# Offsetting the counting semaphores of the attention output stores and of the streamed weight units so that in-loop waits start above zero

A Trainium2 kernel in raw Bass, reviewed for correctness before it was run.

## The reference

~~~python
import math
import jax, jax.numpy as jnp
from jax import lax
import numpy as np
D_MODEL = 1024
BATCH = 1
SEQ = 1024
DEPTH = 1
RET_HEADS = 4
RET_DK = 64
RET_DV = 128
RET_QK = RET_HEADS * RET_DK
RET_V = RET_HEADS * RET_DV
CHUNK = 128
FOX_HEADS = 8
FOX_DH = 64
FOX_W = FOX_HEADS * FOX_DH
Q_BLOCK = 128
D_FF = -(-8 * D_MODEL // (3 * 256)) * 256
ROPE_BASE = 10000.0
EPS = 1e-6
IN_SIZES = (RET_QK, RET_QK, RET_V, RET_V, FOX_W, FOX_W, FOX_W, FOX_HEADS, D_MODEL, D_MODEL)
IN_COLS = sum(IN_SIZES)
def rmsnorm(x, g):
    xf = x.astype(jnp.float32)
    y = xf * lax.rsqrt(jnp.mean(xf * xf, axis=-1, keepdims=True) + EPS)
    return (y * g.astype(jnp.float32)).astype(x.dtype)
def rotary(x, pos):
    half = x.shape[-1] // 2
    inv_freq = 1.0 / (ROPE_BASE ** (jnp.arange(half, dtype=jnp.float32) / half))
    ang = pos[:, None] * inv_freq[None, :]
    cos = jnp.cos(ang)[None, :, None, :]
    sin = jnp.sin(ang)[None, :, None, :]
    xf = x.astype(jnp.float32)
    x1, x2 = xf[..., :half], xf[..., half:]
    return jnp.concatenate([x1 * cos - x2 * sin, x1 * sin + x2 * cos], axis=-1)
def retention_chunkwise(q, k, v):
    B, S, H, dk = q.shape
    dv = v.shape[-1]
    n = S // CHUNK
    log_g = jnp.log1p(-(2.0 ** (-5.0 - jnp.arange(H, dtype=jnp.float32))))
    qc = q.astype(jnp.float32).reshape(B, n, CHUNK, H, dk)
    kc = k.astype(jnp.float32).reshape(B, n, CHUNK, H, dk)
    vc = v.astype(jnp.float32).reshape(B, n, CHUNK, H, dv)
    idx = jnp.arange(CHUNK, dtype=jnp.float32)
    diff = idx[:, None] - idx[None, :]
    decay = jnp.where(diff[None] >= 0, jnp.exp(jnp.maximum(diff, 0.0)[None] * log_g[:, None, None]), 0.0)
    scores = jnp.einsum('bnihd,bnjhd->bnhij', qc, kc) * decay[None, None]
    intra = jnp.einsum('bnhij,bnjhe->bnihe', scores, vc)
    zeta = jnp.exp((CHUNK - 1.0 - idx)[None, :] * log_g[:, None])
    chunk_kv = jnp.einsum('bnjhd,hj,bnjhe->bnhde', kc, zeta, vc)
    g_chunk = jnp.exp(CHUNK * log_g)[:, None, None]
    def step(r_prev, kv):
        return g_chunk * r_prev + kv, r_prev
    r0 = jnp.zeros((B, H, dk, dv), jnp.float32)
    _, states = lax.scan(step, r0, jnp.moveaxis(chunk_kv, 1, 0))
    states = jnp.moveaxis(states, 0, 1)
    xi = jnp.exp((idx + 1.0)[None, :] * log_g[:, None]).T
    inter = jnp.einsum('bnihd,bnhde->bnihe', qc, states) * xi[None, None, :, :, None]
    return (intra + inter).reshape(B, S, H, dv)
def forgetting_attention(q, k, v, log_f):
    B, S, H, d = q.shape
    nb = S // Q_BLOCK
    scale = 1.0 / math.sqrt(d)
    c = jnp.cumsum(log_f, axis=1).transpose(0, 2, 1)
    qh = q.transpose(0, 2, 1, 3)
    kh = k.transpose(0, 2, 1, 3)
    vh = v.transpose(0, 2, 1, 3)
    qb = qh.reshape(B, H, nb, Q_BLOCK, d).transpose(2, 0, 1, 3, 4)
    cb = c.reshape(B, H, nb, Q_BLOCK).transpose(2, 0, 1, 3)
    pos_k = jnp.arange(S)
    def block(args):
        i, q_blk, c_blk = args
        s = jnp.einsum('bhqd,bhkd->bhqk', q_blk, kh).astype(jnp.float32) * scale
        s = s + c_blk[..., None] - c[:, :, None, :]
        pos_q = i * Q_BLOCK + jnp.arange(Q_BLOCK)
        mask = pos_k[None, :] <= pos_q[:, None]
        s = jnp.where(mask[None, None], s, -jnp.inf)
        p = jax.nn.softmax(s, axis=-1)
        return jnp.einsum('bhqk,bhkd->bhqd', p.astype(vh.dtype), vh)
    out = lax.map(block, (jnp.arange(nb), qb, cb))
    return out.transpose(1, 2, 0, 3, 4).reshape(B, H, S, d).transpose(0, 2, 1, 3)
def split_cols(z):
    offs = np.cumsum(np.array(IN_SIZES))[:-1].tolist()
    return jnp.split(z, offs, axis=-1)
def first_inputs(seed: int = 0) -> dict:
    key = jax.random.key(seed)
    ks = jax.random.split(key, 16)
    f32 = jnp.float32
    nrm = lambda k, shp: jax.random.normal(k, shp, f32)
    L = DEPTH
    return {
        "x": nrm(ks[0], (BATCH, SEQ, D_MODEL)),
        "g_mix": 1.0 + 0.02 * nrm(ks[1], (L, D_MODEL)),
        "w_in": nrm(ks[2], (L, D_MODEL, IN_COLS)) * D_MODEL ** -0.5,
        "b_forget": 1.0 + 0.5 * nrm(ks[3], (L, FOX_HEADS)),
        "g_ret_norm": 1.0 + 0.02 * nrm(ks[4], (L, RET_V)),
        "w_ret_o": nrm(ks[5], (L, RET_V, D_MODEL)) * RET_V ** -0.5,
        "g_fox_q": 1.0 + 0.02 * nrm(ks[6], (L, FOX_DH)),
        "g_fox_k": 1.0 + 0.02 * nrm(ks[7], (L, FOX_DH)),
        "w_fox_o": nrm(ks[8], (L, FOX_W, D_MODEL)) * FOX_W ** -0.5,
        "w_out": nrm(ks[9], (L, D_MODEL, D_MODEL)) * D_MODEL ** -0.5,
        "g_ffn": 1.0 + 0.02 * nrm(ks[10], (L, D_MODEL)),
        "w_gate": nrm(ks[11], (L, D_MODEL, D_FF)) * D_MODEL ** -0.5,
        "w_up": nrm(ks[12], (L, D_MODEL, D_FF)) * D_MODEL ** -0.5,
        "w_down": nrm(ks[13], (L, D_FF, D_MODEL)) * D_FF ** -0.5,
    }
def first_block(x, g_mix, w_in, b_forget, g_ret_norm, w_ret_o, g_fox_q, g_fox_k, w_fox_o,
              w_out, g_ffn, w_gate, w_up, w_down):
    B, S, _ = x.shape
    pos = jnp.arange(S, dtype=jnp.float32)
    for l in range(DEPTH):
        h = rmsnorm(x, g_mix[l])
        z = h @ w_in[l]
        q_r, k_r, v_r, gt_r, q_f, k_f, v_f, f_f, a_r, a_f = split_cols(z)
        q_r = rotary(q_r.reshape(B, S, RET_HEADS, RET_DK), pos)
        k_r = rotary(k_r.reshape(B, S, RET_HEADS, RET_DK), pos) * (RET_DK ** -0.5)
        v_r = v_r.reshape(B, S, RET_HEADS, RET_DV)
        o_r = retention_chunkwise(q_r, k_r, v_r)
        mu = jnp.mean(o_r, axis=-1, keepdims=True)
        var = jnp.mean(jnp.square(o_r - mu), axis=-1, keepdims=True)
        o_r = ((o_r - mu) * lax.rsqrt(var + EPS)).reshape(B, S, RET_V) * g_ret_norm[l].astype(jnp.float32)
        o_r = (jax.nn.silu(gt_r.astype(jnp.float32)) * o_r).astype(x.dtype)
        y_r = o_r @ w_ret_o[l]
        q_f = rmsnorm(q_f.reshape(B, S, FOX_HEADS, FOX_DH), g_fox_q[l])
        k_f = rmsnorm(k_f.reshape(B, S, FOX_HEADS, FOX_DH), g_fox_k[l])
        v_f = v_f.reshape(B, S, FOX_HEADS, FOX_DH)
        log_f = jax.nn.log_sigmoid(f_f.astype(jnp.float32) + b_forget[l].astype(jnp.float32))
        o_f = forgetting_attention(q_f, k_f, v_f, log_f).reshape(B, S, FOX_W).astype(x.dtype)
        y_f = o_f @ w_fox_o[l]
        merged = (jax.nn.sigmoid(a_r.astype(jnp.float32)) * y_r.astype(jnp.float32)
                  + jax.nn.sigmoid(a_f.astype(jnp.float32)) * y_f.astype(jnp.float32)).astype(x.dtype)
        x = x + merged @ w_out[l]
        h2 = rmsnorm(x, g_ffn[l])
        ff = (jax.nn.silu(h2 @ w_gate[l]) * (h2 @ w_up[l])) @ w_down[l]
        x = x + ff
    return x
ROPE_THETA = 10000.0
RMS_EPS = 1e-6
NEG_INF = -1e30
MLA_HEADS = 8
MLA_Q_RANK = 256
MLA_KV_RANK = 128
MLA_NOPE_DIM = 64
MLA_ROPE_DIM = 32
MLA_V_DIM = 64
MLA_QK_DIM = MLA_NOPE_DIM + MLA_ROPE_DIM
MLA_WIDTH = MLA_HEADS * MLA_V_DIM
DIL_CONFIGS = ((128, 1), (512, 4), (2048, 16))
DIL_GROUPS = len(DIL_CONFIGS)
DIL_HEADS_PER_GROUP = 8
DIL_HEAD_DIM = 64
DIL_HEADS = DIL_GROUPS * DIL_HEADS_PER_GROUP
DIL_QKV_WIDTH = DIL_HEADS * DIL_HEAD_DIM
DIL_WIDTH = DIL_HEADS_PER_GROUP * DIL_HEAD_DIM
IN_SPLITS = (MLA_Q_RANK, MLA_KV_RANK, MLA_ROPE_DIM, MLA_WIDTH,
             DIL_QKV_WIDTH, DIL_QKV_WIDTH, DIL_QKV_WIDTH, DIL_WIDTH,
             D_MODEL, D_MODEL)
IN_WIDTH = sum(IN_SPLITS)
def rmsnorm_2(x, g):
    xf = x.astype(jnp.float32)
    xf = xf * lax.rsqrt(jnp.mean(xf * xf, axis=-1, keepdims=True) + RMS_EPS)
    return xf.astype(x.dtype) * g
def rope(t, positions):
    dim = t.shape[-1]
    inv_freq = ROPE_THETA ** (-jnp.arange(0, dim, 2, dtype=jnp.float32) / dim)
    ang = positions.astype(jnp.float32)[..., None] * inv_freq
    ang = jnp.concatenate([ang, ang], axis=-1)[:, :, None, :]
    cos, sin = jnp.cos(ang).astype(t.dtype), jnp.sin(ang).astype(t.dtype)
    t1, t2 = t[..., : dim // 2], t[..., dim // 2:]
    rot = jnp.concatenate([-t2, t1], axis=-1)
    return t * cos + rot * sin
def mla_attention(c_q, c_kv, k_rope, positions, q_norm_g, kv_norm_g, w_uq, w_ukv):
    B, S, _ = c_q.shape
    q = (rmsnorm_2(c_q, q_norm_g) @ w_uq).reshape(B, S, MLA_HEADS, MLA_QK_DIM)
    q = jnp.concatenate([q[..., :MLA_NOPE_DIM], rope(q[..., MLA_NOPE_DIM:], positions)], axis=-1)
    q = q * (MLA_QK_DIM ** -0.5)
    kv = (rmsnorm_2(c_kv, kv_norm_g) @ w_ukv).reshape(B, S, MLA_HEADS, MLA_NOPE_DIM + MLA_V_DIM)
    k_nope, v = kv[..., :MLA_NOPE_DIM], kv[..., MLA_NOPE_DIM:]
    k_pe = rope(k_rope[:, :, None, :], positions)
    k = jnp.concatenate([k_nope, jnp.broadcast_to(k_pe, (B, S, MLA_HEADS, MLA_ROPE_DIM))], axis=-1)
    n_blk = S // Q_BLOCK
    qb = q.reshape(B, n_blk, Q_BLOCK, MLA_HEADS, MLA_QK_DIM).transpose(1, 0, 2, 3, 4)
    def one_block(q_blk):
        s = jnp.einsum('bqhd,bkhd->bhqk', q_blk, k).astype(jnp.float32)
        p = jax.nn.softmax(s, axis=-1).astype(v.dtype)
        return jnp.einsum('bhqk,bkhd->bqhd', p, v)
    out = lax.map(one_block, qb)
    return out.transpose(1, 0, 2, 3, 4).reshape(B, S, MLA_WIDTH)
def dilated_group(q, k, v, dilation, side):
    B, S, H, D = q.shape
    L = S // dilation
    nb = -(-L // side)
    Lp = nb * side
    def to_sub(t):
        t = t.reshape(B, L, dilation, H, D).transpose(0, 2, 3, 1, 4)
        return jnp.pad(t, ((0, 0), (0, 0), (0, 0), (0, Lp - L), (0, 0)))
    def neighbourhood(t):
        tp = jnp.pad(t, ((0, 0), (0, 0), (0, 0), (side, side), (0, 0)))
        tb = tp.reshape(B, dilation, H, nb + 2, side, D)
        return jnp.concatenate([tb[:, :, :, :-2], tb[:, :, :, 1:-1], tb[:, :, :, 2:]], axis=4)
    qb = to_sub(q).reshape(B, dilation, H, nb, side, D)
    kb = neighbourhood(to_sub(k))
    vb = neighbourhood(to_sub(v))
    a = jnp.arange(side)[:, None]
    c = jnp.arange(3 * side)[None, :]
    key_pos = (jnp.arange(nb)[:, None, None] - 1) * side + c[None]
    valid = (c >= a)[None] & (c <= a + 2 * side)[None] & (key_pos >= 0) & (key_pos < L)
    s = jnp.einsum('brhnqd,brhnkd->brhnqk', qb, kb).astype(jnp.float32) * (D ** -0.5)
    s = jnp.where(valid, s, NEG_INF)
    m = jnp.max(s, axis=-1, keepdims=True)
    p = jnp.exp(s - m)
    den = jnp.sum(p, axis=-1)
    o = jnp.einsum('brhnqk,brhnkd->brhnqd', p.astype(v.dtype), vb).astype(jnp.float32) / den[..., None]
    lse = m[..., 0] + jnp.log(den)
    o = o.reshape(B, dilation, H, Lp, D)[:, :, :, :L].transpose(0, 3, 1, 2, 4).reshape(B, S, H, D)
    lse = lse.reshape(B, dilation, H, Lp)[:, :, :, :L].transpose(0, 3, 1, 2).reshape(B, S, H)
    return o, lse
def dilated_mixture(q, k, v, positions):
    B, S, _ = q.shape
    q = rope(q.reshape(B, S, DIL_HEADS, DIL_HEAD_DIM), positions)
    k = rope(k.reshape(B, S, DIL_HEADS, DIL_HEAD_DIM), positions)
    v = v.reshape(B, S, DIL_HEADS, DIL_HEAD_DIM)
    outs, lses = [], []
    for g, (window, dilation) in enumerate(DIL_CONFIGS):
        sl = slice(g * DIL_HEADS_PER_GROUP, (g + 1) * DIL_HEADS_PER_GROUP)
        o, lse = dilated_group(q[:, :, sl], k[:, :, sl], v[:, :, sl], dilation, window // (2 * dilation))
        outs.append(o)
        lses.append(lse)
    outs = jnp.stack(outs, axis=0)
    alpha = jax.nn.softmax(jnp.stack(lses, axis=0), axis=0)
    out = jnp.sum(alpha[..., None] * outs, axis=0)
    return out.reshape(B, S, DIL_WIDTH).astype(q.dtype)
def hybrid_layer(x, positions, attn_norm_g, w_in, b_gate, mla_q_norm_g, mla_kv_norm_g,
                 w_uq, w_ukv, w_o_mla, w_o_dil, w_out):
    h = rmsnorm_2(x, attn_norm_g)
    proj = h @ w_in
    split_points = [int(p) for p in np.cumsum(IN_SPLITS)[:-1]]
    (c_q, c_kv, k_rope, z_mla, q_dil, k_dil, v_dil, z_dil,
     g_mla, g_dil) = jnp.split(proj, split_points, axis=-1)
    a_out = mla_attention(c_q, c_kv, k_rope, positions, mla_q_norm_g, mla_kv_norm_g, w_uq, w_ukv)
    y_mla = (a_out * jax.nn.silu(z_mla)) @ w_o_mla
    d_out = dilated_mixture(q_dil, k_dil, v_dil, positions)
    y_dil = (d_out * jax.nn.silu(z_dil)) @ w_o_dil
    gate_mla = jax.nn.sigmoid(g_mla + b_gate[:D_MODEL])
    gate_dil = jax.nn.sigmoid(g_dil + b_gate[D_MODEL:])
    merged = gate_mla * y_mla + gate_dil * y_dil
    return x + merged @ w_out
def second_inputs(seed: int = 0) -> dict:
    key = jax.random.key(seed)
    ks = jax.random.split(key, 14)
    f32 = jnp.float32
    def normal(k, shape, fan_in):
        return jax.random.normal(k, shape, f32) * fan_in ** -0.5
    def gain(k, shape):
        return 1.0 + 0.02 * jax.random.normal(k, shape, f32)
    x = jax.random.normal(ks[0], (BATCH, SEQ, D_MODEL), f32)
    positions = jnp.broadcast_to(jnp.arange(SEQ, dtype=jnp.int32)[None, :], (BATCH, SEQ))
    return {
        "x": x,
        "positions": positions,
        "attn_norm_g": gain(ks[1], (DEPTH, D_MODEL)),
        "w_in": normal(ks[2], (DEPTH, D_MODEL, IN_WIDTH), D_MODEL),
        "b_gate": 0.02 * jax.random.normal(ks[3], (DEPTH, 2 * D_MODEL), f32),
        "mla_q_norm_g": gain(ks[4], (DEPTH, MLA_Q_RANK)),
        "mla_kv_norm_g": gain(ks[5], (DEPTH, MLA_KV_RANK)),
        "w_uq": normal(ks[6], (DEPTH, MLA_Q_RANK, MLA_HEADS * MLA_QK_DIM), MLA_Q_RANK),
        "w_ukv": normal(ks[7], (DEPTH, MLA_KV_RANK, MLA_HEADS * (MLA_NOPE_DIM + MLA_V_DIM)), MLA_KV_RANK),
        "w_o_mla": normal(ks[8], (DEPTH, MLA_WIDTH, D_MODEL), MLA_WIDTH),
        "w_o_dil": normal(ks[9], (DEPTH, DIL_WIDTH, D_MODEL), DIL_WIDTH),
        "w_out": normal(ks[10], (DEPTH, D_MODEL, D_MODEL), D_MODEL),
        "final_norm_g": gain(ks[11], (D_MODEL,)),
    }
def second_block(x, positions, attn_norm_g, w_in, b_gate, mla_q_norm_g, mla_kv_norm_g,
              w_uq, w_ukv, w_o_mla, w_o_dil, w_out, final_norm_g):
    h = x
    for layer in range(DEPTH):
        h = hybrid_layer(h, positions, attn_norm_g[layer], w_in[layer], b_gate[layer],
                         mla_q_norm_g[layer], mla_kv_norm_g[layer], w_uq[layer], w_ukv[layer],
                         w_o_mla[layer], w_o_dil[layer], w_out[layer])
    return rmsnorm_2(h, final_norm_g)
def setup_inputs(seed=0):
    out = dict(first_inputs(seed))
    for name, value in second_inputs(seed + 1).items():
        if name != "x":
            out[name + "_2"] = value
    return out
def reference(
    x, g_mix, w_in, b_forget, g_ret_norm, w_ret_o, g_fox_q, g_fox_k, w_fox_o, w_out, g_ffn,
    w_gate, w_up, w_down, positions_2, attn_norm_g_2, w_in_2, b_gate_2, mla_q_norm_g_2,
    mla_kv_norm_g_2, w_uq_2, w_ukv_2, w_o_mla_2, w_o_dil_2, w_out_2, final_norm_g_2,
):
    x = first_block(
        x, g_mix, w_in, b_forget, g_ret_norm, w_ret_o, g_fox_q, g_fox_k, w_fox_o, w_out, g_ffn,
        w_gate, w_up, w_down,
    )
    return second_block(
        x, positions_2, attn_norm_g_2, w_in_2, b_gate_2, mla_q_norm_g_2, mla_kv_norm_g_2,
        w_uq_2, w_ukv_2, w_o_mla_2, w_o_dil_2, w_out_2, final_norm_g_2,
    )
_drawn_inputs = setup_inputs
def setup_inputs(seed=0):
    import zlib
    import numpy as np
    out = dict(_drawn_inputs(seed))
    spreads = {}
    factors = {'g_mix': 3.223,
     'g_ret_norm': 8.0,
     'g_fox_q': 8.0,
     'g_fox_k': 8.0,
     'g_ffn': 4.223,
     'attn_norm_g_2': 8.0,
     'b_gate_2': 22.437,
     'mla_q_norm_g_2': 8.0,
     'mla_kv_norm_g_2': 8.0,
     'final_norm_g_2': 2.669}
    for name, (base, spread) in spreads.items():
        noise = np.random.default_rng([zlib.crc32(name.encode()), seed]).standard_normal(out[name].shape)
        drawn = base * np.exp(spread * noise) if base else spread * noise
        out[name] = __import__('jax').numpy.asarray(drawn.astype(out[name].dtype))
    for name, factor in factors.items():
        out[name] = (out[name] * factor).astype(out[name].dtype)
    return out
~~~

## The kernel before

This version passed the check below.

Parts that the change does not touch are left out, as marked.

~~~python
from contextlib import ExitStack
import numpy as np
import concourse.bass as bass
from concourse import mybir
F32 = mybir.dt.float32
F32R = mybir.dt.float32r
I32 = mybir.dt.int32
ACT = mybir.ActivationFunctionType
ALU = mybir.AluOpType
AX = mybir.AxisListType.X
P = 128
S = 1024
D = 1024
NT = S // P
KT = D // P
HALF = 512
D_FF = 2816
FT = D_FF // P
EPS = 1e-6
NEG = -1e30
RH = 4
MLA_SCALE = 96 ** -0.5
QSCALE = 64 ** -0.5
W_DIL = 1024 + 256 + 128
C1 = dict(qk=0, v=512, gate=1024, q=1536, k=2048, vf=2560, f=3072, a_r=3080, a_f=4104)
C2 = dict(lat=0, z_mla=416, q=928, k=2464, v=4000, z_dil=5536, g_mla=6048, g_dil=7072)
LAT = 416
CONST = {}
# ... lines 29 to 33 left out
N_CONST = _at
def constants():
# ... lines 36 to 45 left out
    put("gam", np.tile(np.exp(P * log_g), (P, 1)))
    f64 = (10000.0 ** (-np.arange(32) / 32.0)).astype(np.float32)
    f32 = (10000.0 ** (-np.arange(16) / 16.0)).astype(np.float32)
    put("freq", np.tile(np.concatenate([f64, f32]), (P, 1)))
# ... lines 50 to 113 left out
U_A, U_F, U_FOX, U_MERGE, U_OUT, U_UP, U_DOWN, U_LAT, U_MLA, U_DIL, U_Z = 24, 2, 32, 48, 16, 88, 44, 8, 8, 96, 16
N_UNITS = U_A + U_F + U_FOX + 2 * U_MERGE + 2 * U_OUT + U_UP + U_DOWN + U_LAT + U_MLA + U_DIL + U_Z
class Line:
# ... lines 117 to 120 left out
    def start(self, eng):
        if self.loops:
            eng.sem_inc(self.sem, self.per)
    def at(self, step, i=0):
        return i * self.per + (self.pos[step] + self.per if self.loops else self.pos[step])
# ... lines 126 to 138 left out
def build_two_blocks(nc, x, g_mix, b_forget, g_ret, g_fq, g_fk, g_ffn, pos, g_attn, b_gate,
                     g_mq, g_mkv, g_final, consts, stream, out, stop=None, dbg=None):
    root = ExitStack()
    with root:
        def sb(name, shape, dt=F32, scope=root):
            return scope.enter_context(nc.sbuf_tensor(name, shape, dt))
        def sem(name):
            return root.enter_context(nc.semaphore(name))
        def scratch(name, shape):
            return nc.dram_tensor(name, shape, F32, kind="Internal").ap()
# ... lines 149 to 153 left out
        ps = root.enter_context(nc.psum_tensor("ps", [P, 8, HALF], F32))
# ... lines 155 to 166 left out
        raw_in = [sem("raw_in0"), sem("raw_in1")]
        w_hi, w_split, begun = sem("w_hi"), sem("w_split"), sem("units_begun")
        barrier_sem, const_in, io_in = sem("barrier"), sem("const_in"), sem("io_in")
        def const(name):
# ... lines 171 to 178 left out
        def gemm_tokens(pe, units, n, u0, bank_free, line, steps, xh=hth, xl=htl, cols=slice(0, None)):
            last = units[-1][-1]
            for j, blocks in enumerate(units):
                use_unit(pe, u0 + j)
                for k, c in blocks:
                    first, final = (j == 0 and (k, c) == blocks[0]), (k, c) == last
                    for t in range(NT):
                        if first:
                            bank_free(t)
                        for q, (a, b) in enumerate(((xh, wh), (xh, wl), (xl, wh))):
                            ins = nc.tensor.matmul(ps[:, t, 0:n], a[:, k, P * t:P * t + P], b[:, j % 2, c:c + n],
                                                   start=first and q == 0, stop=final and q == 2)
                            if (k, c) == blocks[0] and t == 0 and q == 0:
                                ins.then_inc(begun, 1)
                        if final:
                            line.did(ins, steps[t])
        def gemm_features(pe, blocks, u0, bank_free, line):
            for n, (ah, al, k, bank, first, step) in enumerate(blocks):
# ... lines 197 to 201 left out
                for half in range(2):
                    for q, (w, a) in enumerate(((wh, ah), (wl, ah), (wh, al))):
# ... lines 204 to 206 left out
                        if n % 4 == 0 and half == 0 and q == 0:
                            ins.then_inc(begun, 1)
                if step:
                    line.did(ins, step)
        class NormStage:
            def __init__(self, name, scope, source, gain, final=False):
# ... lines 213 to 224 left out
                self.p = Line(sem(name + "_pe"), [f"tr{t}.{h}" for t in range(NT) for h in range(2)])
                self.stored = sem(name + "_stored")
            def load(self, act):
                n = 16
# ... lines 229 to 233 left out
            def act(self, act):
# ... lines 235 to 244 left out
                if self.final:
                    for t in range(NT):
                        self.v.wait(act, f"xn{t}")
                        act.dma_start(out_rows[:, t, :], self.XN[:, t % 2, :]).then_inc(self.stored, 16)
                        act.wait_ge(self.stored, 16 * t + 16)
                    return
                for t in range(NT):
# ... lines 252 to 256 left out
            def dve(self, dve):
# ... lines 258 to 260 left out
                def scaled(t):
                    if t >= 2:
                        if self.final:
                            dve.wait_ge(self.stored, 16 * t - 16)
                        else:
                            self.p.wait(dve, f"tr{t - 2}.1")
# ... lines 267 to 297 left out
        class Retention:
            def __init__(self, scope):
# ... lines 300 to 315 left out
                with ExitStack() as over:
# ... lines 317 to 322 left out
                    self.sf = sb("ret_sf", [P, 4, P], F32, over)
                self.loaded, self.stored = sem("ret_loaded"), sem("ret_stored")
                ts = range(NT)
                self.a = Line(sem("ret_act"), flat(
# ... lines 327 to 341 left out
            def act(self, act):
# ... lines 343 to 391 left out
                act.dma_start(heads_dram[0].rearrange("k p n -> p k n"),
                              self.T[:, 2:4, :].rearrange("p a (k n) -> p (a k) n", k=2)).then_inc(self.stored, 16)
                act.wait_ge(self.stored, 16)
            def dve(self, dve):
                a, v, p = self.a, self.v, self.p
# ... lines 397 to 400 left out
                T = [self.T[:, k, :].rearrange("p (t h n) -> p t h n", t=NT, h=8) for k in range(4)]
# ... lines 402 to 537 left out
        class Attention:
            NI = 16
            def __init__(self, name, branch, width, scale, prep_a, prep_v, prep_p, n_v, q_rows, n_q):
                self.name, self.branch, self.width, self.scale = name, branch, width, scale
                self.groups = lambda b: -(-width(b) // HALF)
                W = max(width(b) for b in range(NT))
# ... lines 544 to 550 left out
                self.p = Line(sem(name + "_pe"), flat(prep_p, "s0", *[flat(
                    [f"s{n + 1}"] if n < 15 else [], [f"t{n}.{g}" for g in range(self.groups(n // 2))],
                    f"pv{n}") for n in range(16)]), loops=True)
                self.stored = sem(name + "_stored")
                self.n_v, self.n_q = n_v, n_q
            def alloc(self, scope, overlay=None):
# ... lines 557 to 565 left out
                self.Pr = sb(n + "_p", [P, 2, self.W], F32, o)
                self.PTh = sb(n + "_pth", [P, self.W], F32R, o)
                self.PTl = sb(n + "_ptl", [P, self.W], F32R, o)
            def scores(self, b):
                return ps[:, 0:3, :].rearrange("p a b -> p (a b)")[:, 0:self.width(b)]
            def group(self, b, g):
                w = self.width(b)
                return slice(HALF * g, min(HALF * g + HALF, w))
            def act(self, act, i):
                a, v, p = self.a, self.v, self.p
                def exp(n):
                    v.wait(act, f"ng{n}", i)
                    if n >= 2:
                        p.wait(act, f"t{n - 2}.{self.groups(n // 2 - 1) - 1}", i)
                    a.did(nc.scalar.activation(self.Pr[:, n % 2, 0:self.width(n // 2)], self.scores(n // 2), ACT.Exp,
                                               bias=self.nm[:, 1, n:n + 1], scale=self.scale,
                                               accum_out=self.rs[:, 0, n:n + 1]), f"ex{n}")
                exp(0)
                for n in range(16):
                    b = n // 2
                    for g in range(self.groups(b)):
                        p.wait(act, f"t{n}.{g}", i)
                        if n:
                            p.wait(act, f"pv{n - 1}", i)
                        to = self.group(b, g)
                        a.did(nc.scalar.activation(self.PTh[:, to], ps[:, 3 + g, 0:to.stop - to.start], ACT.Copy), f"hi{n}.{g}")
                        if g == 0 and n < 15:
                            exp(n + 1)
                    p.wait(act, f"pv{n}", i)
                    if n == 0:
                        act.wait_ge(self.stored, 16 * i)
                    src = ps[0:64, 6 + n % 2, 0:P]
                    dst = self.out_cols(n % 2, b)
                    a.did(nc.scalar.activation(dst, src, ACT.Copy), f"ev{n}")
                a.wait(act, "ev15", i)
                act.dma_start(heads_dram[self.branch][i].rearrange("(h d) t -> d h t", h=2), self.OT[:]).then_inc(self.stored, 16)
            def out_cols(self, hh, b):
                return self.OT[:, hh, P * b:P * b + P]
            def dve(self, dve, i):
                a, v, p = self.a, self.v, self.p
                def row_max(n):
                    p.wait(dve, f"s{n}", i)
                    v.did(nc.vector.reduce_max(self.nm[:, 0, n:n + 1], self.scores(n // 2), AX), f"mx{n}")
                    v.wait(dve, f"mx{n}", i)
                    v.did(nc.vector.tensor_scalar(self.nm[:, 1, n:n + 1], self.nm[:, 0, n:n + 1], -self.scale, None, ALU.mult), f"ng{n}")
                row_max(0)
                for n in range(16):
                    b = n // 2
                    a.wait(dve, f"ex{n}", i)
                    v.did(nc.vector.reciprocal(self.rs[:, 1, n:n + 1], self.rs[:, 0, n:n + 1]), f"rc{n}")
                    v.wait(dve, f"rc{n}", i)
                    pr = self.Pr[:, n % 2, 0:self.width(b)]
                    v.did(nc.vector.tensor_scalar(pr, pr, self.rs[:, 1, n:n + 1], None, ALU.mult), f"nr{n}")
                    if n < 15:
                        row_max(n + 1)
                    for g in range(self.groups(b)):
                        a.wait(dve, f"hi{n}.{g}", i)
                        to = self.group(b, g)
                        v.did(nc.vector.tensor_tensor(self.PTl[:, to], ps[:, 3 + g, 0:to.stop - to.start],
                                                      self.PTh[:, to], ALU.subtract), f"lo{n}.{g}")
            def pe(self, pe, i):
# ... lines 627 to 691 left out
        class Fox(Attention):
            AUG = 66
            def __init__(self, scope):
                ts = range(NT)
                tq = [f"{w}.{h}" for w in range(4) for h in range(2)]
                super().__init__("fox", 1, lambda b: P * (b + 1), 1.0,
                                 flat([f"z{t}" for t in ts], "sq", "sqrt", "vh", ["th" + x for x in tq]),
                                 flat("ssum", "rec", "rq", "qn", "qg", "cq", "ck", "vl", ["tl" + x for x in tq]),
                                 flat([f"g{t}" for t in ts], ["tq" + x for x in tq]), NT, None, 4)
                self.alloc(scope)
                self.Z = sb("fox_z", [P, NT, 384], F32, scope)
                self.J = sb("fox_j", [P, NT, 4, 64], F32, scope)
                self.st = sb("fox_stage", [P, NT, 4, self.AUG], F32, scope)
                self.G = sb("fox_g", [P, 4, 64], F32, scope)
                self.ss = sb("fox_ss", [P, 2, NT, 4], F32, scope)
                self.loaded, self.ones_set = sem("fox_loaded"), sem("fox_ones")
                self.tr = tiles_transposed(self.p, self.a, self.v, self, 4, self.AUG, lambda t, w: self.st[:, t, w, :])
            def pieces(self, b, hh):
                w = P * (b + 1)
                out = []
                for col in range(0, w, HALF):
                    n = min(HALF, w - col)
                    last = col + n == w
                    out.append((lambda Q: Q[0:self.AUG, hh, P * b:P * b + P],
                                lambda Q, col=col, n=n: Q[0:self.AUG, 2 + hh, col:col + n], col, n,
                                ("part", causal_r[:], n - P) if last else None))
                return out
            def value_tiles(self, b):
                return list(range(b + 1))
            def act_all(self, act):
                a, v, p = self.a, self.v, self.p
                for w in range(4):
                    act.dma_start(self.G[:, w, :], (g_fq if w < 2 else g_fk)[0].partition_broadcast(P)).then_inc(self.loaded, 16)
                a.start(act)
                with act.Fori(0, 4) as i:
                    p.wait_before(act, "pv15", i)
                    for t in range(NT):
                        p.wait(act, f"g{t}", i)
                        a.did(nc.scalar.activation(self.Z[:, t, :], ps[:, t, 0:384], ACT.Copy), f"z{t}")
                    a.wait(act, "z7", i)
                    v.wait_before(act, "lo15.1", i)
                    zqk = self.Z[:, :, 0:256].rearrange("p t (w n) -> p t w n", w=4)
                    a.did(nc.scalar.activation(self.J[:], zqk, ACT.Square), "sq")
                    v.wait(act, "ssum", i)
                    a.did(nc.scalar.activation(self.ss[:, 1], self.ss[:, 0], ACT.Sqrt, scale=1.0 / 64, bias=EPS), "sqrt")
                    a.did(nc.scalar.activation(self.Vh[:], self.Z[:, :, 256:384], ACT.Copy), "vh")
                    self.tr[1](act, i, range(4))
                    self.act(act, i)
                act.wait_ge(self.stored, 64)
            def dve_all(self, dve):
                a, v, p = self.a, self.v, self.p
                nc.vector.memset(self.st[:, :, 0:2, 64], 1.0).then_inc(self.ones_set, 1)
                nc.vector.memset(self.st[:, :, 2:4, 65], 1.0).then_inc(self.ones_set, 1)
                dve.wait_ge(self.ones_set, 2)
                dve.wait_ge(self.loaded, 64)
                v.start(dve)
                with dve.Fori(0, 4) as i:
                    a.wait(dve, "sq", i)
                    v.did(nc.vector.reduce_sum(self.ss[:, 0], self.J[:], AX), "ssum")
                    a.wait(dve, "sqrt", i)
                    v.did(nc.vector.reciprocal(self.ss[:, 0], self.ss[:, 1]), "rec")
                    v.wait(dve, "rec", i)
                    v.did(nc.vector.tensor_scalar(self.ss[:, 0, :, 0:2], self.ss[:, 0, :, 0:2], QSCALE, None, ALU.mult), "rq")
                    v.wait(dve, "rq", i)
                    zqk = self.Z[:, :, 0:256].rearrange("p t (w n) -> p t w n", w=4)
                    v.did(nc.vector.tensor_tensor(self.J[:], zqk, self.ss[:, 0].unsqueeze(3).to_broadcast([P, NT, 4, 64]), ALU.mult), "qn")
                    v.wait(dve, "qn", i)
                    v.did(nc.vector.tensor_tensor(self.st[:, :, :, 0:64], self.J[:], self.G[:].unsqueeze(1).to_broadcast([P, NT, 4, 64]), ALU.mult), "qg")
                    c = ccum[:, bass.ds(i, 1), :, :].rearrange("p j t h -> p (j t) h")
                    v.did(nc.vector.tensor_copy(self.st[:, :, 0:2, 65], c), "cq")
                    v.did(nc.vector.tensor_scalar(self.st[:, :, 2:4, 64], c, -1.0, None, ALU.mult), "ck")
                    a.wait(dve, "vh", i)
                    v.did(nc.vector.tensor_tensor(self.Vl[:], self.Z[:, :, 256:384], self.Vh[:], ALU.subtract), "vl")
                    self.tr[2](dve, i, range(4))
                    self.dve(dve, i)
            def pe_all(self, pe, u0):
                a, v, p = self.a, self.v, self.p
                p.start(pe)
                with pe.Fori(0, 4) as i:
# ... lines 771 to 898 left out
        class OutProjection:
            def __init__(self, name, norm, merge, source):
                self.norm, self.merge, self.source = norm, merge, source
                self.loaded, self.stored = sem(name + "_loaded"), sem(name + "_stored")
                self.v = Line(sem(name + "_dve"), [f"x{c}.{t}" for c in range(2) for t in range(NT)])
                self.p = Line(sem(name + "_pe"), [f"g{c}.{t}" for c in range(2) for t in range(NT)])
            def act(self, act, store):
                act.dma_start(self.norm.X[:], self.source).then_inc(self.loaded, 16)
                self.v.wait(act, "x1.7")
                if store:
                    act.dma_start(x1_dram, self.norm.X[:]).then_inc(self.stored, 16)
                    act.wait_ge(self.stored, 16)
            def dve(self, dve):
                dve.wait_ge(self.loaded, 16)
# ... lines 913 to 958 left out
        class Down:
            def __init__(self, scope, ff, x_dram):
# ... lines 961 to 964 left out
                self.full, self.added = sem("down_full"), sem("down_added")
                self.loaded, self.stored = sem("down_loaded"), sem("down_stored")
            def act(self, act):
                self.ff.v.wait(act, "m1", FT // 2 - 1)
# ... lines 969 to 976 left out
                act.wait_ge(self.added, 2 * NT)
                act.dma_start(x1_dram, self.X[:]).then_inc(self.stored, 16)
                act.wait_ge(self.stored, 16)
            def dve(self, dve):
                dve.wait_ge(self.loaded, 16)
# ... lines 982 to 993 left out
            def pe(self, pe, u0):
                def step(i, s, c, first=False, final=False):
# ... lines 996 to 998 left out
                    for t in range(NT):
                        if first and c:
                            pe.wait_ge(self.added, t + 1)
                        for q, (a, b) in enumerate(((self.fh, wh), (self.fh, wl), (self.fl, wh))):
                            ins = nc.tensor.matmul(ps[:, t, :], a[:, s, P * t:P * t + P], b[:, s, :],
                                                   start=first and q == 0, stop=final and q == 2)
                            if t == 0 and q == 0:
                                ins.then_inc(begun, 1)
                            if t == 0 and q == 1:
                                ins.then_inc(self.kdone, 1)
                        if final:
                            ins.then_inc(self.full, 1)
                pe.sem_inc(self.kdone, 1)
                for c in range(2):
                    step(0, 0, c, first=True)
# ... lines 1014 to 1035 left out
        class Latent:
# ... lines 1037 to 1074 left out
            def dve(self, dve):
                a, v, p = self.a, self.v, self.p
                ts, tt = nc.vector.tensor_scalar, nc.vector.tensor_tensor
                W = self.w
# ... lines 1079 to 1123 left out
                a.wait(pe, "z7")
                v.wait(pe, "g")
                for w in range(3):
                    for h in range(2):
                        for t in range(4):
                            ins = nc.tensor.transpose(ps[:, 2 * w + h, P * t:P * t + P], self.J[:, 4 * h + t, P * w:P * w + P], ident[:])
                        p.did(ins, f"tq{w}.{h}")
        class Latents(Attention):
            DQ = 96
            def __init__(self, scope, lat):
                self.lat = lat
                ts = range(NT)
                tq = [f"{w}.{h}" for w in range(4) for h in range(2)]
                super().__init__("mla", 2, lambda b: S, 1.0,
                                 flat([f"z{t}" for t in ts], "kn", "kr", "vh", ["th" + x for x in tq]),
                                 flat("qs", rope_steps("q"), "vl", ["tl" + x for x in tq]),
                                 flat([f"gq{t}" for t in ts], [f"g{t}" for t in ts], ["tq" + x for x in tq]), NT, None, 4)
                self.alloc(scope)
                self.Z = sb("mla_z", [P, NT, 448], F32, scope)
                self.st = sb("mla_stage", [P, NT, 4, self.DQ], F32, scope)
                self.T = sb("mla_t", [P, 2, NT, 2, 16], F32, scope)
                self.tr = tiles_transposed(self.p, self.a, self.v, self, 4, self.DQ, lambda t, w: self.st[:, t, w, :])
            def pieces(self, b, hh):
                return [(lambda Q: Q[0:self.DQ, hh, P * b:P * b + P],
                         lambda Q, c=c: Q[0:self.DQ, 2 + hh, c:c + HALF], c, HALF, None) for c in (0, HALF)]
            def value_tiles(self, b):
                return list(range(NT))
            def act_all(self, act):
                a, v, p = self.a, self.v, self.p
                a.start(act)
                with act.Fori(0, 4) as i:
                    p.wait_before(act, "pv15", i)
                    for t in range(NT):
                        p.wait(act, f"g{t}", i)
                        a.did(nc.scalar.activation(self.Z[:, t, :], ps[:, t, 0:448], ACT.Copy), f"z{t}")
                    a.wait(act, "z7", i)
                    kv = self.Z[:, :, 192:448].rearrange("p t (h n) -> p t h n", h=2)
                    a.did(nc.scalar.activation(self.st[:, :, 2:4, 0:64], kv[:, :, :, 0:64], ACT.Copy), "kn")
                    a.did(nc.scalar.activation(self.st[:, :, 2:4, 64:96], kpe[:].unsqueeze(2).to_broadcast([P, NT, 2, 32]), ACT.Copy), "kr")
                    v.wait_before(act, "lo15.1", i)
                    a.did(nc.scalar.activation(self.Vh[:].rearrange("p t (h n) -> p t h n", h=2), kv[:, :, :, 64:128], ACT.Copy), "vh")
                    self.tr[1](act, i, range(4))
                    self.act(act, i)
                act.wait_ge(self.stored, 64)
            def dve_all(self, dve):
                a, v, p = self.a, self.v, self.p
                v.start(dve)
                with dve.Fori(0, 4) as i:
                    a.wait(dve, "z7", i)
                    q = self.Z[:, :, 0:192].rearrange("p t (h n) -> p t h n", h=2)
                    v.did(nc.vector.tensor_scalar(self.st[:, :, 0:2, :], q, MLA_SCALE, None, ALU.mult), "qs")
                    v.wait(dve, "qs", i)
                    cs = [rope2[:, j, :, 32:48].unsqueeze(2).to_broadcast([P, NT, 2, 16]) for j in range(2)]
                    rope(dve, v, i, "q", self.st[:, :, 0:2, 64:80], self.st[:, :, 0:2, 80:96], cs[0], cs[1], self.T[:, 0], self.T[:, 1])
                    a.wait(dve, "vh", i)
                    kv = self.Z[:, :, 192:448].rearrange("p t (h n) -> p t h n", h=2)
                    v.did(nc.vector.tensor_tensor(self.Vl[:].rearrange("p t (h n) -> p t h n", h=2), kv[:, :, :, 64:128],
                                                  self.Vh[:].rearrange("p t (h n) -> p t h n", h=2), ALU.subtract), "vl")
                    self.tr[2](dve, i, range(4))
                    self.dve(dve, i)
            def pe_all(self, pe, u0):
                a, v, p = self.a, self.v, self.p
                C = dict(h=self.lat.CTh, l=self.lat.CTl)
                W = dict(h=wh, l=wl)
                p.start(pe)
                with pe.Fori(0, 4) as i:
                    a.wait_before(pe, "ev15", i)
                    v.wait_before(pe, "lo15.1", i)
                    for unit, blocks, n, c0, name in ((0, ((0, 0), (1, 192)), 192, 0, "gq"), (1, ((2, 0),), 256, 192, "g")):
                        use_unit(pe, u0 + 2 * i + unit)
                        for t in range(NT):
                            for k, c in blocks:
                                for q, (m, r) in enumerate((("h", "h"), ("h", "l"), ("l", "h"))):
                                    ins = nc.tensor.matmul(ps[:, t, c0:c0 + n], C[m][:, k, P * t:P * t + P], W[r][:, unit, c:c + n],
                                                           start=k != 1 and q == 0, stop=k != 0 and q == 2)
                                    if t == 0 and k != 1 and q == 0:
                                        ins.then_inc(begun, 1)
                            p.did(ins, f"{name}{t}")
                    a.wait(pe, "kr", i)
# ... lines 1203 to 1206 left out
        class Dilated(Attention):
# ... lines 1208 to 1228 left out
                self.masks_in, self.masks = sem("dil_masks_in"), sem("dil_masks")
                self.v_out, self.v_in = sem("dil_v_out"), sem("dil_v_in")
                self.tr = tiles_transposed(self.p, self.a, self.v, self, 6, P,
                                           lambda t, w: (self.ZQ if w < 3 else self.ZK)[:, t, P * (w % 3):P * (w % 3) + P])
            def gathered(self):
                return self.T[:].rearrange("p a b -> p (a b)")[:, 0:2048].rearrange("p (k n) -> p k n", k=16)
            def pieces(self, b, hh):
                ga, be, r = b % 4, b // 4, b
                rows = slice(64 * hh, 64 * hh + 64)
                def own(w):
                    return lambda Q: Q[rows, w, :].rearrange("d (v m) -> d m v", m=8)[:, b, :]
                def cls(w):
                    return lambda Q: Q[rows, w, :].rearrange("d (u m) -> d m u", m=4)[:, ga, :]
                return [(own(0), lambda Q: Q[rows, 3, 0:HALF], 0, HALF, ("all", self.m0[:, 12 - r:12 - r + HALF])),
                        (own(0), lambda Q: Q[rows, 3, HALF:S], HALF, HALF, ("all", self.m0[:, 12 - r + HALF:12 - r + S])),
                        (own(1), cls(4), S, 256, ("all", self.m1[:, 256 * be:256 * be + 256])),
                        (own(2), own(5), S + 256, P, ("all", self.m2[:]))]
            def value_tiles(self, b):
                return list(range(8)) + [8 + 2 * (b % 4), 9 + 2 * (b % 4), 16 + b]
            def out_cols(self, hh, b):
                return self.OT[:, hh, :].rearrange("d (v m) -> d m v", m=8)[:, b, :]
            def act_all(self, act):
                a, v, p = self.a, self.v, self.p
                T = self.T[:].rearrange("p a b -> p (a b)")
                for n, at, w in (("m0", 0, 1040), ("m1", 1040, 512), ("m2", 1552, 128)):
                    act.dma_start(T[:, at:at + w], const(n)).then_inc(self.masks_in, 16)
                act.wait_ge(self.masks_in, 48)
                for m, at, w in ((self.m0, 0, 1040), (self.m1, 1040, 512), (self.m2, 1552, 128)):
                    nc.scalar.activation(m[:], T[:, at:at + w], ACT.Copy).then_inc(self.masks, 1)
                a.start(act)
                with act.Fori(0, 4) as i:
                    p.wait_before(act, "pv15", i)
                    for w, z in (("q", self.ZQ), ("k", self.ZK), ("v", self.ZQ)):
                        for t in range(NT):
                            p.wait(act, f"g{w}{t}", i)
                            if w == "v" and t == 0:
                                p.wait(act, "tq2.1", i)
                            a.did(nc.scalar.activation(z[:, t, :], ps[:, t, 0:384], ACT.Copy), f"z{w}{t}")
                        if w == "k":
                            self.tr[1](act, i, range(3))
                    a.wait(act, "zv7", i)
                    vd = vd_dram[i]
                    act.dma_start(vd.rearrange("(t p) c -> p t c", p=P), self.ZQ[:]).then_inc(self.v_out, 16)
                    a.did(nc.scalar.activation(self.Vh[:, 0:8, :], self.ZQ[:, :, 0:128], ACT.Copy), "v0h")
                    act.wait_ge(self.v_out, 16 * i + 16)
                    v.wait(act, "kf", i)
                    g = self.gathered()
                    g1 = vd[:, 128:256].rearrange("(half p rho) c -> rho p half c", half=2, rho=4)
                    for rho in range(4):
                        act.dma_start(g[:, 2 * rho:2 * rho + 2, :], g1[rho]).then_inc(self.v_in, 16)
                    act.dma_start(g[:, 8:16, :], vd[:, 256:384].rearrange("(p b) c -> p b c", b=8)).then_inc(self.v_in, 16)
                    self.tr[1](act, i, range(3, 6))
                    act.wait_ge(self.v_in, 80 * i + 80)
                    a.did(nc.scalar.activation(self.Vh[:, 8:24, :], g, ACT.Copy), "v1h")
                    v.wait(act, "v1l", i)
                    self.act(act, i)
                act.wait_ge(self.stored, 64)
            def dve_all(self, dve):
                a, v, p = self.a, self.v, self.p
                dve.wait_ge(self.masks, 3)
                v.start(dve)
                with dve.Fori(0, 4) as i:
                    for w, z in (("q", self.ZQ), ("k", self.ZK)):
                        a.wait(dve, f"z{w}7", i)
                        if w == "k":
                            v.wait(dve, "qf", i)
                        zz = z[:].rearrange("p t (h r n) -> p t h r n", h=6, r=2)
                        cs = [rope2[:, j, :, 0:32].unsqueeze(2).to_broadcast([P, NT, 6, 32]) for j in range(2)]
                        t = [self.T[:, j, :].rearrange("p (t h n) -> p t h n", t=NT, h=6) for j in range(2)]
                        rope(dve, v, i, w, zz[:, :, :, 0, :], zz[:, :, :, 1, :], cs[0], cs[1], t[0], t[1])
                    self.tr[2](dve, i, range(3))
                    a.wait(dve, "v0h", i)
                    v.did(nc.vector.tensor_tensor(self.Vl[:, 0:8, :], self.ZQ[:, :, 0:128], self.Vh[:, 0:8, :], ALU.subtract), "v0l")
                    self.tr[2](dve, i, range(3, 6))
                    a.wait(dve, "v1h", i)
                    v.did(nc.vector.tensor_tensor(self.Vl[:, 8:24, :], self.gathered(), self.Vh[:, 8:24, :], ALU.subtract), "v1l")
                    self.dve(dve, i)
            def pe_all(self, pe, u0):
                a, v, p = self.a, self.v, self.p
                k8 = [[(k, 0)] for k in range(KT)]
                p.start(pe)
                with pe.Fori(0, 4) as i:
                    a.wait_before(pe, "ev15", i)
                    v.wait_before(pe, "lo15.2", i)
                    gemm_tokens(pe, k8, 384, u0 + 24 * i, lambda t: None, p, [f"gq{t}" for t in range(NT)])
                    gemm_tokens(pe, k8, 384, u0 + 24 * i + 8, lambda t: a.wait(pe, f"zq{t}", i), p, [f"gk{t}" for t in range(NT)])
                    a.wait(pe, "zk7", i)
# ... lines 1316 to 1330 left out
        with ExitStack() as s:
            s.enter_context(nc.sbuf_tensor("merge1_inputs", [P, 8 * S * 2], F32))
            split1 = SplitHeads(s, merge1)
        with ExitStack() as s:
            s.enter_context(nc.sbuf_tensor("merge1_features", [P, 24 * S], F32))
# ... lines 1336 to 1348 left out
        merge2 = scoped(lambda s: Merge("merge2", s, (2, 3), b_gate))
        with ExitStack() as s:
            s.enter_context(nc.sbuf_tensor("merge2_inputs", [P, 8 * S * 2], F32))
            gate2 = GateHeads(s, merge2)
        norm4 = scoped(lambda s: NormStage("norm4", s, None, g_final, final=True))
        out1 = OutProjection("out1", norm2, merge1, x_rows)
        out2 = OutProjection("out2", norm4, merge2, x1_dram)
        u = {}
        at = 0
        for name, n in (("ret", U_A + U_F), ("fox", U_FOX), ("merge1", U_MERGE), ("out1", U_OUT), ("up", U_UP),
                        ("down", U_DOWN), ("lat", U_LAT), ("mla", U_MLA), ("dil", U_DIL), ("gate2", U_Z),
                        ("merge2", U_MERGE), ("out2", U_OUT)):
            u[name] = at
            at += n
        block = root.enter_context(nc.Block())
        zero_set = sem("zero_set")
        @block.sync
        def _(sp):
            with sp.Fori(0, N_UNITS // 2) as j:
                for s in range(2):
                    sp.wait_ge(w_split, 2 * j + s + 1)
                    sp.dma_start(raw[:, s, :], stream[bass.ds(2 * j + s, 1)].rearrange("a p n -> (a p) n")).then_inc(raw_in[s], 16)
        @block.gpsimd
        def _(pool):
            nc.gpsimd.memset(zeros[:], 0.0).then_inc(zero_set, 1)
            pool.wait_ge(zero_set, 1)
            pool.sem_inc(w_split, 2)
            with pool.Fori(0, N_UNITS // 2) as j:
                for s in range(2):
                    pool.wait_ge(raw_in[s], 16 * j + 16)
                    pool.wait_ge(begun, 2 * j + s)
                    nc.gpsimd.tensor_tensor(wh[:, s, :], raw[:, s, :], zeros[:].to_broadcast([P, HALF]), ALU.add).then_inc(w_hi, 1)
                    pool.wait_ge(w_hi, 2 * j + s + 1)
                    nc.gpsimd.tensor_tensor(wl[:, s, :], raw[:, s, :], wh[:, s, :], ALU.subtract).then_inc(w_split, 1)
        consts_ready = sem("consts_ready")
        @block.scalar
        def _(act):
            act.dma_start(ident[:], const("ident")).then_inc(const_in, 16)
            act.dma_start(small[:, 0:436], consts[:, 128:128 + 436]).then_inc(const_in, 16)
            act.wait_ge(const_in, 32)
            nc.scalar.activation(identr[:], ident[:], ACT.Copy).then_inc(consts_ready, 1)
            nc.scalar.activation(causal_r[:], causal, ACT.Copy).then_inc(consts_ready, 1)
            norm1.act(act)
            barrier(act, 1)
            ret.act(act)
            barrier(act, 2)
            fox.act_all(act)
            barrier(act, 3)
            split1.act(act)
            merge1.act(act)
            barrier(act, 4)
            out1.act(act, True)
            norm2.act(act)
            barrier(act, 5)
            ff.act(act)
            down.act(act)
            barrier(act, 6)
            norm3.act(act)
            barrier(act, 7)
            lat.act(act)
            barrier(act, 8)
# ... lines 1410 to 1421 left out
            norm1.dve(dve)
            barrier(dve, 1)
            ret.dve(dve)
            barrier(dve, 2)
            fox.dve_all(dve)
            barrier(dve, 3)
            split1.dve(dve)
            merge1.dve(dve)
            barrier(dve, 4)
            out1.dve(dve)
            norm2.dve(dve)
            barrier(dve, 5)
            ff.dve(dve)
            down.dve(dve)
            barrier(dve, 6)
            norm3.dve(dve)
            barrier(dve, 7)
            lat.dve(dve)
            barrier(dve, 8)
            mla.dve_all(dve)
            barrier(dve, 9)
            dil.dve_all(dve)
            barrier(dve, 10)
            gate2.dve(dve)
            merge2.dve(dve)
            barrier(dve, 11)
            out2.dve(dve)
            norm4.dve(dve)
        @block.tensor
        def _(pe):
            pe.wait_ge(consts_ready, 2)
            norm1.pe(pe)
            barrier(pe, 1)
            ret.pe(pe, u["ret"])
            barrier(pe, 2)
            fox.pe_all(pe, u["fox"])
            barrier(pe, 3)
            split1.pe(pe)
            merge1.pe(pe, u["merge1"])
            barrier(pe, 4)
            out1.pe(pe, u["out1"])
            norm2.pe(pe)
            barrier(pe, 5)
            ff.pe(pe, u["up"])
            down.pe(pe, u["down"])
            barrier(pe, 6)
            norm3.pe(pe)
            barrier(pe, 7)
            lat.pe(pe, u["lat"])
            barrier(pe, 8)
            mla.pe_all(pe, u["mla"])
            barrier(pe, 9)
            dil.pe_all(pe, u["dil"])
            barrier(pe, 10)
            gate2.pe(pe, u["gate2"])
            merge2.pe(pe, u["merge2"])
            barrier(pe, 11)
            out2.pe(pe, u["out2"])
_SMALL = ["x", "g_mix", "b_forget", "g_ret_norm", "g_fox_q", "g_fox_k", "g_ffn", "positions_2", "attn_norm_g_2",
          "b_gate_2", "mla_q_norm_g_2", "mla_kv_norm_g_2", "final_norm_g_2"]
def kernel(**inputs):
# ... lines 1483 to 1491 left out
    for name, a in given.items():
        arrays[f"in_{name}_dram"] = a
        args.append(nc.dram_tensor(f"in_{name}_dram", a.shape, _mybir.dt.from_np(a.dtype), kind="ExternalInput").ap())
    out = nc.dram_tensor("out_dram", (1, S, D), F32, kind="ExternalOutput").ap()
# ... lines 1496 to 1499 left out
~~~

## The change

The waits inside hardware loops on the attention stages' `stored` semaphore and on the weight stream's `begun` semaphore used to ask for zero on the first trip. This version gives each semaphore one step of credit before its loop and raises every matching wait by the same step. The first trip then waits for a real increment, as the `Line` semaphores, `w_split` and `kdone` already do. Data movement and arithmetic are meant to stay the same.

~~~diff
--- before.py
+++ after.py
@@ -592,9 +592,9 @@
                         if g == 0 and n < 15:
                             exp(n + 1)
                     p.wait(act, f"pv{n}", i)
                     if n == 0:
-                        act.wait_ge(self.stored, 16 * i)
+                        act.wait_ge(self.stored, 16 * i + 16)
                     src = ps[0:64, 6 + n % 2, 0:P]
                     dst = self.out_cols(n % 2, b)
                     a.did(nc.scalar.activation(dst, src, ACT.Copy), f"ev{n}")
                 a.wait(act, "ev15", i)
@@ -722,8 +722,9 @@
                 a, v, p = self.a, self.v, self.p
                 for w in range(4):
                     act.dma_start(self.G[:, w, :], (g_fq if w < 2 else g_fk)[0].partition_broadcast(P)).then_inc(self.loaded, 16)
                 a.start(act)
+                act.sem_inc(self.stored, 16)
                 with act.Fori(0, 4) as i:
                     p.wait_before(act, "pv15", i)
                     for t in range(NT):
                         p.wait(act, f"g{t}", i)
@@ -736,9 +737,9 @@
                     a.did(nc.scalar.activation(self.ss[:, 1], self.ss[:, 0], ACT.Sqrt, scale=1.0 / 64, bias=EPS), "sqrt")
                     a.did(nc.scalar.activation(self.Vh[:], self.Z[:, :, 256:384], ACT.Copy), "vh")
                     self.tr[1](act, i, range(4))
                     self.act(act, i)
-                act.wait_ge(self.stored, 64)
+                act.wait_ge(self.stored, 80)
             def dve_all(self, dve):
                 a, v, p = self.a, self.v, self.p
                 nc.vector.memset(self.st[:, :, 0:2, 64], 1.0).then_inc(self.ones_set, 1)
                 nc.vector.memset(self.st[:, :, 2:4, 65], 1.0).then_inc(self.ones_set, 1)
@@ -1150,8 +1151,9 @@
                 return list(range(NT))
             def act_all(self, act):
                 a, v, p = self.a, self.v, self.p
                 a.start(act)
+                act.sem_inc(self.stored, 16)
                 with act.Fori(0, 4) as i:
                     p.wait_before(act, "pv15", i)
                     for t in range(NT):
                         p.wait(act, f"g{t}", i)
@@ -1163,9 +1165,9 @@
                     v.wait_before(act, "lo15.1", i)
                     a.did(nc.scalar.activation(self.Vh[:].rearrange("p t (h n) -> p t h n", h=2), kv[:, :, :, 64:128], ACT.Copy), "vh")
                     self.tr[1](act, i, range(4))
                     self.act(act, i)
-                act.wait_ge(self.stored, 64)
+                act.wait_ge(self.stored, 80)
             def dve_all(self, dve):
                 a, v, p = self.a, self.v, self.p
                 v.start(dve)
                 with dve.Fori(0, 4) as i:
@@ -1255,8 +1257,9 @@
                 act.wait_ge(self.masks_in, 48)
                 for m, at, w in ((self.m0, 0, 1040), (self.m1, 1040, 512), (self.m2, 1552, 128)):
                     nc.scalar.activation(m[:], T[:, at:at + w], ACT.Copy).then_inc(self.masks, 1)
                 a.start(act)
+                act.sem_inc(self.stored, 16)
                 with act.Fori(0, 4) as i:
                     p.wait_before(act, "pv15", i)
                     for w, z in (("q", self.ZQ), ("k", self.ZK), ("v", self.ZQ)):
                         for t in range(NT):
@@ -1281,9 +1284,9 @@
                     act.wait_ge(self.v_in, 80 * i + 80)
                     a.did(nc.scalar.activation(self.Vh[:, 8:24, :], g, ACT.Copy), "v1h")
                     v.wait(act, "v1l", i)
                     self.act(act, i)
-                act.wait_ge(self.stored, 64)
+                act.wait_ge(self.stored, 80)
             def dve_all(self, dve):
                 a, v, p = self.a, self.v, self.p
                 dve.wait_ge(self.masks, 3)
                 v.start(dve)
@@ -1375,9 +1378,9 @@
             pool.sem_inc(w_split, 2)
             with pool.Fori(0, N_UNITS // 2) as j:
                 for s in range(2):
                     pool.wait_ge(raw_in[s], 16 * j + 16)
-                    pool.wait_ge(begun, 2 * j + s)
+                    pool.wait_ge(begun, 2 * j + s + 1)
                     nc.gpsimd.tensor_tensor(wh[:, s, :], raw[:, s, :], zeros[:].to_broadcast([P, HALF]), ALU.add).then_inc(w_hi, 1)
                     pool.wait_ge(w_hi, 2 * j + s + 1)
                     nc.gpsimd.tensor_tensor(wl[:, s, :], raw[:, s, :], wh[:, s, :], ALU.subtract).then_inc(w_split, 1)
         consts_ready = sem("consts_ready")
@@ -1448,8 +1451,9 @@
             out2.dve(dve)
             norm4.dve(dve)
         @block.tensor
         def _(pe):
+            pe.sem_inc(begun, 1)
             pe.wait_ge(consts_ready, 2)
             norm1.pe(pe)
             barrier(pe, 1)
             ret.pe(pe, u["ret"])
~~~

## The check

The check is the build for the chip, then a run in the instruction-level simulator with its race detector on. The run must end, and the outputs must be finite and agree with the reference within bounds. The ways it can end:

A. it passes
B. a data race: two accesses to the same memory (SBUF, PSUM or DRAM) that nothing orders, a PSUM bank conflict among them
C. a semaphore race: a wait that different increments can meet, or an increment or clear that is not ordered with a wait and can change what the wait sees
D. deadlock or hang: instructions wait on each other for ever, whether the build finds the cycle, the simulator stops, or the run times out
E. NaN or inf turns up in an output or on the way
F. wrong values: finite, but they differ from the reference by more than the check allows
G. a read of memory that was never written or still holds another tile's data, or an access out of bounds
H. the build refuses the kernel: no space, an operand or instruction that the hardware rules do not allow, or a check of the builder such as low-precision accumulation
I. the chip stops the program with an error

## The review, before the run

The change touches only semaphore arithmetic. The risks are a missed partner of an offset, a wait that became weaker or impossible, and mixing an engine increment with DMA increments on one semaphore.

**`begun`, weight slots `wh`/`wl`.** PE reads the slots, and the GpSimd loop writes slot `s` for unit n = 2j+s.
- The old wait was `begun >= n`. The new one is `begun >= n+1`, with one `pe.sem_inc(begun, 1)` at the top of the PE program. The condition on real units is the same: n units have begun.
- Unit n overwrites the slot of unit n-2. Unit n-1's first matmul completes after all matmuls of n-2, because PE completes matmuls in order. The slot is therefore free.
- n=0: the wait is for 1, and the credit supplies it. It precedes `pe.wait_ge(consts_ready, 2)` and depends on nothing, so there is no cycle.
- n=1: the wait is for 2, the credit plus unit 0's first matmul. Unit 0 needs only its own split, so it can run.
- The last unit, n=445, waits for 446. The credit plus units 0 to 444 gives exactly 446. N_UNITS is 446, which is even.
- The credit is ordered before the first matmul increment. That matmul needs weights that GpSimd writes only after seeing `begun >= 1`.
- The shown increments, in `gemm_tokens`, `gemm_features`, `Down` and `Latents`, stay at one per unit. The GpSimd wait is the only wait on `begun` in view. A wait in an omitted line would now be one unit too weak; nothing shown suggests one.

**`stored`, output buffer `OT`.** ACT writes `OT` by the `ev{n}` copies, and one DMA per trip reads it.
- `Attention.act` is shared by `Fox`, `Latents` and `Dilated`. All three gain `act.sem_inc(self.stored, 16)` before `Fori`, and all three final waits go from 64 to 80. Each has its own `sem(name + "_stored")`.
- Trip 0 waits for 16, which is the credit. Trip 1 waits for 32: the credit plus store 0. Trip 3 waits for 64: the credit plus stores 0 to 2. The final 80 is the credit plus four stores.
- Only one store is in flight at a time, because trip i's wait precedes store i. A partial DMA count therefore cannot stand in for an earlier store. The full count still means that `OT` has been read and `heads_dram` written before the barrier.
- On trip 0 the wait for 16 stands before the first `dma_start` on this semaphore, so the credit cannot be confused with the DMA's increments.
- `Retention`, `NormStage`, `OutProjection` and `Down` own separate `stored` semaphores and do not use `Attention.act`. Their unshifted waits remain right.

**Place of least trust.** `stored` now receives both an ACT `sem_inc` and DMA increments. The Trainium skill's page "DMA: Bandwidth & Descriptors" advises a dedicated DMA semaphore that is zero at first DMA use. Here it is 16 at first use. The other DMA semaphores in view are incremented by DMAs alone, so this mix is new. A builder check or the race detector could object. Against that, 16 is a whole DMA step, waits stay at multiples of 16, and later trips already issue DMAs on a non-zero count. The increments are also totally ordered by ACT's program order and its own wait.

**`sem_inc` forms.** `Line.start` already does this on engines with larger steps, `pe.sem_inc(self.kdone, 1)` on PE, and `pool.sem_inc(w_split, 2)` on GpSimd. The expressions `2*j+s+1` and `16*i+16` already occur in the same loops, for `w_hi` and `v_out`.

**Unchanged.** Matmul flags, PSUM banks, shapes, dtypes, SBUF allocation and numerics are as in the passing version. No data hazard is loosened in the code shown, and no wait asks for more than will arrive.

Chances: A 83%, B 3%, C 5%, D 3%, E 0.5%, F 1%, G 0.5%, H 3%, I 1%.

Forecast: A

## The result

The version passed the check.

## Which parts matter

Each of these was run through the same check:

- the change without its part at lines 726 to 740 (from `with act.Fori(0, 4) as i:`) of the kernel before: deadlocked ("DeadlockException: Deadlock detected! / simulate(): machine quiescent with 15 timeline(s) still parked — deadlock: /   core 0 I-104: parked on SemWait { wait: SyncWait { sync_type: semaphore, id: 104, ant_name: Some("units_begun"), wait_mode: sem_ge_reg, wait_value: None, wait_reg: Some("Pool_tmp_101") }, receive_overhead_ns: 35 }")
- the change without its part at lines 1167 to 1259 (from `act.wait_ge(self.stored, 64)`) of the kernel before: deadlocked ("DeadlockException: Deadlock detected! / simulate(): machine quiescent with 33 timeline(s) still parked — deadlock: /   core 0 I-10279: parked on DeviceAcquire { device: Engine { engine: PE, component: WAIT_STAGE }, role: OTHER, parts: DeviceParts { mask: 65535, mode: 0 } }")
- the change without its part at lines 1379 to 1452 (from `pool.wait_ge(begun, 2 * j + s)`) of the kernel before: passed the check

## Why

In the code shown every offset has its partner, so the offset waits mean what the old ones meant.

**`stored`, which orders reuse of `OT`.** ACT writes `OT` in the `ev{n}` copies. One DMA per trip reads it and ends in `.then_inc(self.stored, 16)`.
- The shared wait is now `act.wait_ge(self.stored, 16 * i + 16)`. Trip 0 needs 16, which is the credit. Trip 1 needs 32, the credit plus store 0. Trip 3 needs 64, the credit plus three stores.
- The final `act.wait_ge(self.stored, 80)` is the credit plus four stores. Trip i's wait stands before store i, so at most one store is in flight and its partial counts cannot replace an earlier store.

Two partial runs bear on the credits of `Fox` and `Dilated`; none leaves out the credit of `Latents`.
- **Without the part at lines 726 to 740.** `Fox` loses its credit and keeps its final 64, while the shared wait still asks for 16 on trip 0. In ACT's program the waiter comes first: the `n == 0` wait in `Attention.act`. The only remaining increment is the store's `then_inc` at the end of the same method. ACT waits for an instruction behind itself.
- The line printed from that run, one of 15 parked timelines, names `units_begun` instead, with a Pool register. This fits a downstream wait: `pool.wait_ge(begun, 2 * j + s + 1)` needs a first matmul that PE issues later, and PE is held up by ACT. The step through `Fox`'s PE code is inferred; those lines are left out.
- **Without the part at lines 1167 to 1259.** `Latents` keeps its final 64, and `Dilated` loses its credit. The second omission makes the same self-wait on `Dilated`'s trip 0. The line printed, one of 33 parked timelines, names a PE wait stage, so placing it in `Dilated` is read from the code.
- The first omission lets `Latents` pass its final wait after the credit and three stores. The deadlock ended that run, and no race was named for it.

**`begun`, which orders reuse of `wh` and `wl`.** PE adds one credit, and GpSimd waits for `2 * j + s + 1`. For unit n both forms mean that n real units have begun.
- Once unit n-1's first matmul has completed, every matmul of n-2 has too, because the Trainium skill's page "TensorE: Matmul & The Clock Gate" has matmuls complete in program order. The slot of n-2 is then free.
- The last unit is 445. It needs 446: the credit plus units 0 to 444.
- The version without both halves of this part passed, so either form suits the check.

**Slips that would break it, not run.**
- A `begun` credit without the raised wait lets GpSimd overwrite unit n-2's slot when only n-2 has begun: a race on the weights.
- The raised wait without the credit makes unit 0 wait for a count of 1, which needs a matmul on unit 0's own weights: a deadlock.
- The `stored` credits with the shared wait left at `16 * i` let trip i overwrite `OT` while store i-1 may still be reading it.

**Not settled.** The kernel before also passed, so nothing shown makes the change as a whole necessary. No run isolates the shared wait, `Latents`' credit, any of the three final waits, or either half of the `begun` pair.

## On a chip

The Trainium skill's page "DMA: Bandwidth & Descriptors" says to dedicate a semaphore to DMA and that it must be 0 at first DMA use, whereas here `act.sem_inc(self.stored, 16)` makes it 16 before the first store. The simulator accepted this; the written rule speaks against it, and no chip run is shown. Nor does anything shown tell whether a chip treats a loop wait for zero differently from the offset wait.

## The review in hindsight

The forecast of A was right. The deciding step was to pair every offset with its partner across the shared method: "All three gain `act.sem_inc(self.stored, 16)` before `Fori`, and all three final waits go from 64 to 80." The runs without a subclass's credit deadlocked, which bears out the pairing of the credits with the shared wait; no run tests the final waits alone.

The count for `begun`, "The condition on real units is the same: n units have begun", agrees with the run that left that whole part out and passed.

The place named as least trusted, engine and DMA increments on one `stored` semaphore, raised no objection in the build, the simulator or its race detector. The suspicion was reasonable, since it rests on a written rule, and for a chip it stays open. The review gave it a small chance and closed it with the order in ACT's own program, which held. No real flaw in the reasoning appears from these runs.

## What to carry to other kernels

When a wait in a shared method is raised by one step, list every subclass that calls the method and check that each gives the credit before its loop and raises its final wait. Here a single missing credit makes ACT wait for an increment that stands behind it in its own program. Where DMAs increment the semaphore, such a credit also goes against the rule quoted under On a chip, so check that before copying the pattern.

In such a deadlock the printed waiter may be on another engine, as `units_begun` on Pool was here. Start from the wait whose increment cannot come, then follow the stall outward.
